# A change to a kernel

A Trainium2 kernel in Tile. Each change is traced through the code before it is run; then its result is given, and at the end why.

## The inputs

From the reference program:

~~~python
D_MODEL = 1024
BATCH = 1
SEQ = 512
DEPTH = 1
N_META = 16
HEAD_DIM = 64
SWA_Q_HEADS = D_MODEL // (2 * HEAD_DIM)
SWA_KV_HEADS = max(SWA_Q_HEADS // 4, 1)
SWA_GROUP = SWA_Q_HEADS // SWA_KV_HEADS
FOX_HEADS = D_MODEL // (2 * HEAD_DIM)
SWA_Q_W = SWA_Q_HEADS * HEAD_DIM
SWA_KV_W = SWA_KV_HEADS * HEAD_DIM
FOX_W = FOX_HEADS * HEAD_DIM
D_MIX = SWA_Q_W + FOX_W
OFF_QA = SWA_Q_W
OFF_KA = OFF_QA + SWA_KV_W
OFF_VA = OFF_KA + SWA_KV_W
OFF_QB = OFF_VA + FOX_W
OFF_KB = OFF_QB + FOX_W
OFF_VB = OFF_KB + FOX_W
D_PROJ = OFF_VB + FOX_HEADS
WINDOW = 128
BLOCK = 128
N_BUCKETS = 32
MAX_DISTANCE = 128
D_FF = -(-8 * D_MODEL // (3 * 256)) * 256
EPS = 1e-6
NEG_INF = -1e30
CHUNK = 64
A_HEADS = 8
A_DK = 128
A_DV = 128
A_QK = A_HEADS * A_DK
A_V = A_HEADS * A_DV
CONV_W = 4
CONV_CH = 2 * A_QK + A_V
B_HEADS = 8
B_DK = 128
B_DV = 128
B_K = B_HEADS * B_DK
B_V = B_HEADS * B_DV
IN_SPLITS = (A_QK, A_QK, A_V, A_HEADS, A_HEADS, A_V, B_K, B_V, B_K, B_V, D_MODEL, D_MODEL)
def setup_inputs(seed=0):
    out = dict(first_inputs(seed))
    for name, value in second_inputs(seed + 1).items():
        if name != "x":
            out[name + "_2"] = value
    return out
def setup_inputs(seed=0):
    import zlib
    import numpy as np
    out = dict(_drawn_inputs(seed))
    spreads = {}
    factors = {'sinks': 8.0,
     'norm1_2': 4.811,
     'a_onorm_2': 19.729,
     'b_lower_bound_2': 31.036,
     'b_onorm_2': 64.0,
     'norm2_2': 30.224,
     'final_norm_2': 8.08}
    for name, (base, spread) in spreads.items():
        noise = np.random.default_rng([zlib.crc32(name.encode()), seed]).standard_normal(out[name].shape)
        drawn = base * np.exp(spread * noise) if base else spread * noise
        out[name] = jnp.asarray(drawn.astype(out[name].dtype))
    for name, factor in factors.items():
        out[name] = (out[name] * factor).astype(out[name].dtype)
    return out
~~~

## The kernel

This version passes the check below. Parts that the changes do not touch are left out, as marked.

~~~python
from contextlib import ExitStack
import numpy as np
import concourse.bass as bass
import concourse.tile as tile
from concourse import mybir
from concourse._compat import with_exitstack
F32 = mybir.dt.float32
F32R = mybir.dt.float32r
BF16 = mybir.dt.bfloat16
I32 = mybir.dt.int32
U32 = mybir.dt.uint32
U8 = mybir.dt.uint8
AF = mybir.ActivationFunctionType
OP = mybir.AluOpType
AX = mybir.AxisListType
PSUM = bass.MemoryType.PSUM
P = 128
T = 512
NB = 4
D = 1024
KC = 8
NM = 16
TE = T + NM
DFF = 2816
NF = DFF // P
RAW = 3
WBUF = 3
FFB = 13
EARLY = 16
U0 = 22
UB = 6
AB = 5
NG = 24
TD = T - P
TB = 16
JG = 8
LEAD = 36
ATT = 3
V1 = ((0, 3), (3, 3), (6, 2))
PROJ1 = [("qa", 0), ("qa", 1), ("qb", 0), ("kb", 0), ("qb", 1), ("kb", 1), ("qa", 2), ("qa", 3), ("qb", 2), ("kb", 2), ("qb", 3), ("kb", 3)]
EPS = 1e-6
NEG = -1e30
TABLES = {"le": "natural_log_exp_and_others", "ex": "exp_and_others"}
class Driver:
    HOP = 180
    TABLE = 1400
    def __init__(self, nc):
        self.nc = nc
        self.slots, self.events, self.live = {}, {}, []
        self.eng = {e: 0.0 for e in "PADG"}
        self.dma, self.table = 0.0, None
    def tokens(self, **tags):
        for k, n in tags.items():
            self.slots[k] = self.slots.get(k, []) + [0.0] * n
    def add(self, g, prio, t=0.0, parent=None):
        r = dict(g=g, t=t, n=prio, parent=parent, kids=0, op=None, last=None)
        self.live.append(r)
        self.step(r)
    def when(self, r):
        op, t = r["op"], r["t"]
        k = op[0]
        if k in self.eng:
            if r["last"] == k:
                t -= self.HOP
            t = max(t, self.eng[k])
            return t + self.TABLE if len(op) > 2 and op[2] != self.table else t
        if k == "acq":
            s = self.slots[op[1]]
            return max(t, min(s)) if s else None
        if k == "wait":
            e = self.events.get(op[1])
            return None if e is None else max(t, e)
        if k == "fork":
            return None if r["kids"] else t
        return t
    def run(self, until=None):
        while self.live and not (until is not None and until in self.events):
            best = None
            for r in self.live:
                t = self.when(r)
                if t is not None and (best is None or (t, r["n"]) < best[:2]):
                    best = (t, r["n"], r)
            assert best is not None, [r["op"] for r in self.live]
            t, _, r = best
            op = r["op"]
            k = op[0]
            r["last"] = k
            if k in self.eng:
                if len(op) > 2 and op[2] != self.table:
                    self.table = op[2]
                    if op[2] in TABLES:
                        self.nc.scalar.preload_act_table_set(TABLES[op[2]])
                self.eng[k] = t + op[1]
                t += op[1] + self.HOP
            elif k == "dma":
                self.dma = max(self.dma, t) + op[1] / 380.0
                t = self.dma + 2000
            elif k == "acq":
                s = self.slots[op[1]]
                s.remove(min(s))
            r["t"] = t
            self.step(r)
    def step(self, r):
        while True:
            op = next(r["g"], None)
            if op is None:
                self.live.remove(r)
                p = r["parent"]
                if p is not None:
                    p["kids"] -= 1
                    p["t"] = max(p["t"], r["t"])
                return
            r["op"] = op
            if op[0] == "rel":
                self.slots[op[1]].append(r["t"])
            elif op[0] == "set":
                self.events[op[1]] = r["t"]
            elif op[0] == "spawn":
                self.add(op[1], op[2] if len(op) > 2 else r["n"], r["t"])
            else:
                if op[0] == "fork":
                    gens = list(op[1])
                    r["kids"] = len(gens)
                    for g in gens:
                        self.add(g, r["n"], r["t"], r)
                return
def act(n, table=None):
    return ("A", 190 + n * 0.833, table) if table else ("A", 190 + n * 0.833)
def vec(n):
    return ("D", 70 + n / 0.96)
def pool(n):
    return ("G", 120 + 2 * n)
def mm32(n, k=1):
    return ("P", k * 1.68 * max(n, 128))
def mmr(n, k=3):
    return ("P", k * 0.425 * n)
def mmt(k):
    return ("P", k * 110)
def g_dma(n, ev):
    yield "dma", n
    yield "set", ev
class Stream:
    def __init__(self, b):
        self.b, self.items, self.raw, self.out = b, [], {}, {}
    def add(self, key, src, w, eng="D"):
        self.items.append((key, src, w, eng))
    def loads(self):
        b = self.b
        for key, src, w, _ in self.items:
            yield "acq", "raw"
            self.raw[key] = b.t(b.wp, [P, 1024], F32, tag="raw", bufs=RAW)[:, :w]
            b.nc.sync.dma_start(self.raw[key], src)
            yield "spawn", g_dma(P * w * 4, ("raw", key))
    def splits(self):
        b = self.b
        for key, src, w, eng in self.items:
# ... lines 157 to 160 left out
            yield act(w)
            b.nc.scalar.copy(hi, raw)
            yield vec(w) if eng == "D" else pool(w)
            (b.nc.vector if eng == "D" else b.nc.gpsimd).tensor_sub(lo, raw, hi.bitcast(F32))
            yield "rel", "raw"
            yield "set", ("w", key)
    def get(self, key):
        yield "wait", ("w", key)
        return self.out.pop(key)
class Builder:
    def __init__(self, ctx, tc, ins, outs, dump=None):
        self.tc, self.nc, self.i, self.o = tc, tc.nc, ins, outs
        self.dumps = dump or {}
        self.n = 0
        self.keep = self.pool(ctx, "keep", 1)
        self.wp = self.pool(ctx, "wp", WBUF)
        self.sm = self.pool(ctx, "sm", 6)
        self.ps = ctx.enter_context(tc.tile_pool(name="ps", bufs=8, space=PSUM, reuse_waits="tile"))
# ... lines 179 to 182 left out
        self.d.tokens(raw=RAW, w=WBUF, pj=2, m=6, hg=0)
        self.xd = tc.dram_tile([T, D], F32, name="xd").rearrange("(b p) d -> p b d", p=P)
    def uid(self, s):
        self.n += 1
        return f"{s}_{self.n}"
    def t(self, pool, shape, dt=F32, tag=None, bufs=None, name=None):
        kw = {}
        if tag is not None:
            kw["tag"] = tag
        if bufs is not None:
            kw["bufs"] = bufs
        return pool.tile(shape, dt, name=self.uid(name or tag or "t"), **kw)
    def pool(self, stack, name, bufs=1, side=None):
        return stack.enter_context(self.tc.tile_pool(name=name, bufs=bufs, side=side, reuse_waits="tile"))
    def dump(self, name, ap, view=None):
        if name in self.dumps:
            d = self.dumps[name]
            if view:
                d = view(d)
            self.nc.sync.dma_start(d, ap)
    def bank(self):
        return self.t(self.ps, [P, 512], F32, tag="bk")
    def move(self, a, b, n):
        for _ in range(n):
            yield "acq", a
            yield "rel", b
    def consts(self):
        nc, k = self.nc, self.keep
        self.ident = k.tile([P, P], F32, name="ident", tag="ident")
        nc.gpsimd.memset(self.ident, 0.0)
        nc.gpsimd.affine_select(out=self.ident, in_=self.ident, compare_op=OP.not_equal, fill=1.0, base=0,
                                pattern=[[-1, P]], channel_multiplier=1)
        self.identb = k.tile([P, P], BF16, name="identb", tag="identb")
        nc.vector.tensor_copy(self.identb, self.ident)
        self.eps = k.tile([P, 1], F32, name="eps", tag="eps")
        nc.vector.memset(self.eps, EPS)
        self.one = k.tile([P, 1], F32, name="one", tag="one")
        nc.vector.memset(self.one, 1.0)
    def weights(self, upto):
        i, add = self.i, self.W.add
# ... lines 223 to 255 left out
    def weights_m(self, name, w, c0, n):
        for half in range(2):
            for c in range(c0, c0 + n, 2):
                k = min(2, c0 + n - c)
                self.W.add((name, half, c), w[half, c:c + k].rearrange("k p n -> p k n"), 512 * k)
    def split(self, raw, hi, lo):
        self.nc.scalar.copy(hi, raw)
        self.nc.vector.tensor_sub(lo, raw, hi.bitcast(F32))
    def split_tiles(self, pool, name, n, width=T, tag=None):
        return [self.t(pool, [P, n, width], F32R, name=name + u, tag=(tag or name) + u) for u in "hl"]
    def normed(self, width=T):
        self.hT = [t_[:, :, :width] for t_ in self.split_tiles(self.hTp, "hT", KC, TE)]
        return self.hT
    def mm3(self, out, a, b, start, stop):
        mm = self.nc.tensor.matmul
        mm(out, a[0], b[0], start=start, stop=False)
        mm(out, a[0], b[1], start=False, stop=False)
        mm(out, a[1], b[0], start=False, stop=stop)
    def g_mm(self, hT, w, ps):
        for kc in range(0, KC, 2):
            yield mmr(sum(c for _, _, c in ps), 6)
            for k in (kc, kc + 1):
                a = [t_[:, k * P:(k + 1) * P] for t_ in w]
                for p, o, c in ps:
                    self.mm3(p, a, [h[:, k, o:o + c] for h in hT], k == 0, k == KC - 1)
    def g_tiles(self, hT, keys, tag, norm, out, lead=3):
# ... lines 282 to 286 left out
        for half in range(2):
# ... lines 288 to 296 left out
        for k in keys[lead:]:
# ... lines 298 to 303 left out
            if g:
                yield "spawn", g, 2
    def rsqrt(self, out, ss, n):
        nc, np_ = self.nc, ss.shape[0]
        v = self.t(self.sm, [P, 2], F32, tag="rsq")[:np_]
        yield vec(1)
        nc.vector.tensor_scalar(v[:, 0:1], ss, 1.0 / n, EPS, OP.mult, OP.add)
        yield act(1, "le")
        nc.scalar.activation(out, v[:, 0:1], AF.Ln)
        yield act(1, "le")
        nc.scalar.activation(out, out, AF.Exp, scale=-0.5)
        yield vec(400)
        nc.vector.scalar_tensor_tensor(v[:, 1:2], out, out, v[:, 0:1], OP.mult, OP.mult)
        nc.vector.tensor_scalar(v[:, 1:2], v[:, 1:2], -0.5, 1.5, OP.mult, OP.add)
        nc.vector.tensor_mul(out, out, v[:, 1:2])
    def g_norm(self, pool_, xb, grow, hT, c0, ev, bufs, np_=P, keep=None):
        nc = self.nc
        y = self.t(pool_, [P, D], F32, tag="ny", bufs=bufs)[:np_]
        ss = self.t(self.sm, [P, 2], F32, tag="nss")[:np_]
        yield act(D)
        nc.scalar.activation(y, xb, AF.Square, accum_out=ss[:, 0:1])
        yield from self.rsqrt(ss[:, 1:2], ss[:, 0:1], D)
        yield vec(D)
        nc.vector.scalar_tensor_tensor(y, xb, ss[:, 1:2], grow[:np_], OP.mult, OP.mult)
        for half in range(2):
            yield "acq", "pj"
            p = self.bank()[:, :4 * np_].rearrange("p (c t) -> p c t", c=4)
            yield mmt(4)
            for c in range(4):
                nc.tensor.transpose(p[:, c, :], y[:, (4 * half + c) * P:(4 * half + c + 1) * P], self.ident[:np_, :np_])
            h, l = (t_[:, 4 * half:4 * half + 4, c0:c0 + np_] for t_ in hT)
            yield act(4 * np_)
            nc.scalar.copy(h, p)
            yield vec(4 * np_)
            nc.vector.tensor_sub(l, p, h.bitcast(F32))
            yield "rel", "pj"
        if keep is not None:
            yield pool(D)
            nc.gpsimd.tensor_copy(keep, y)
        yield "set", ev
    def row(self, pool, name, n=D):
        src = self.i[name]
        tl = pool.tile([P, n], F32, name="row_" + name, tag="row_" + name)
        self.nc.sync.dma_start(tl, bass.AP(tensor=src.tensor, offset=src.offset, ap=[[0, P], [1, n]]))
        return tl
    def g_out_proj(self, name, act, c0, n, outs, free=None):
        def mm(p, c, b, wt, u):
            self.mm3(p, act(c, b), [t_[:, u * 512:(u + 1) * 512] for t_ in wt], c == c0, c == c0 + n - 1)
        for half in range(2):
            ps, held = [None] * NB, []
            for c in range(c0, c0 + n, 2):
                k = min(2, c0 + n - c)
                wt = yield from self.W.get((name, half, c))
                if half and c >= c0 + n - 2 * WBUF:
                    held.append((c, k, wt))
                    continue
                for u in range(k):
                    yield "wait", (name, c + u)
                    for b in range(NB):
                        if ps[b] is None:
                            yield "acq", "m"
                            ps[b] = self.bank()
# ... lines 366 to 368 left out
            for b in range(NB):
                for c, k, wt in held:
                    yield mmr(512, 3 * k)
                    for u in range(k):
                        mm(ps[b], c + u, b, wt, u)
                    if b == NB - 1:
                        yield "rel", "w"
                yield "spawn", outs[half](b, ps[b]), 2
        yield "set", (name, "done")
    def residual(self, pool, post, src, pre, hT, ev, part=None):
        nc = self.nc
        gpost, gpre = self.row(pool, post), self.row(pool, pre)
        y0 = pool.tile([P, NB, 512], F32, name=self.uid("y0"), tag="y0") if part is None else part
        ss = pool.tile([P, NB, 4], F32, name=self.uid("pss"), tag="pss")
        xo = {}
        def half_in(b, p, half):
            y = y0[:, b, half * 512:(half + 1) * 512] if part is not None or half == 0 else p
            if part is not None:
                yield vec(512)
                nc.vector.tensor_add(y, y, p)
            elif half == 0:
                yield act(512)
                nc.scalar.copy(y, p)
            if y is not p:
                yield "rel", "m"
            yield act(512)
            junk = self.t(pool, [P, 512], F32, tag="pjunk", bufs=2)
            nc.scalar.activation(junk, y, AF.Square, accum_out=ss[:, b, half:half + 1])
            if half:
                return y
            yield "set", (ev, "half", b)
        def half0(b, p):
            yield from half_in(b, p, 0)
            if b < 2:
                yield from fetch(b)
        def fetch(b):
            xo[b] = self.t(pool, [P, D], F32, tag="pres", bufs=2)
            yield "dma", 4 * P * D
            nc.sync.dma_start(xo[b], src(b))
            yield "set", (ev, "src", b)
        def done(b, p):
            yield "wait", (ev, "half", b)
            y1 = yield from half_in(b, p, 1)
            yield vec(1)
            nc.vector.tensor_add(ss[:, b, 2:3], ss[:, b, 0:1], ss[:, b, 1:2])
            yield from self.rsqrt(ss[:, b, 3:4], ss[:, b, 2:3], D)
            yield "wait", (ev, "src", b)
            o = xo[b]
            for half, y in ((0, y0[:, b, :512]), (1, y1)):
                c = slice(half * 512, (half + 1) * 512)
                yield vec(1024)
                nc.vector.scalar_tensor_tensor(y, y, ss[:, b, 3:4], gpost[:, c], OP.mult, OP.mult)
                nc.vector.tensor_add(o[:, c], o[:, c], y)
                if half and part is None:
                    yield "rel", "m"
            nc.sync.dma_start(self.xd[:, b, :], o)
            yield "acq", "res"
            yield from self.g_norm(pool, o, gpre, hT, b * P, (ev, b), 2)
            yield "rel", "res"
            if b < 2:
                if b:
                    yield "wait", (ev, "src", 2)
                yield from fetch(b + 2)
        return half0, done
    def g_evac(self, eng, fn, n, tag, ev=None):
        yield act(n) if eng == "A" else vec(n)
        fn()
        if tag:
            yield "rel", tag
        if ev:
            yield "set", ev
    def log1pexp_neg_abs(self, pool_, z, np_, n, tag):
        nc = self.nc
        tl = lambda s: self.t(pool_, [np_, n], F32, tag=tag + s, bufs=1)
        e, u, c, l = tl("e"), tl("u"), tl("c"), tl("l")
        yield vec(n)
        nc.vector.scalar_tensor_tensor(e, z, -1.0, z, OP.mult, OP.max)
        yield act(n, "le")
        nc.scalar.activation(e, e, AF.Exp, scale=-1.0)
        yield vec(2 * n)
        nc.vector.tensor_scalar(u, e, 1.0, None, OP.add)
        nc.vector.scalar_tensor_tensor(c, u, -1.0, e, OP.add, OP.subtract)
        yield act(n, "le")
        nc.scalar.activation(l, u, AF.Ln)
        yield vec(10 * n)
# ... lines 454 to 457 left out
    def block1(self, s2):
        nc, tc, i, d = self.nc, self.tc, self.i, self.d
        xin = i["x"].rearrange("o (b p) d -> p (o b) d", p=P)
        view = lambda a: a.rearrange("o (b p) d -> p (o b) d", p=P)
        d.tokens(res=2)
        with ExitStack() as s1:
            mix = self.pool(s1, "mixp", 1, "right").tile([P, NB, D], F32, name="mix", tag="mix")
# ... lines 465 to 468 left out
            def g_split():
                for c in range(8):
                    yield "acq", "m"
                    p = self.bank()
                    yield mmt(4)
                    for b in range(NB):
                        nc.tensor.transpose(p[:, b * P:(b + 1) * P], mix[:, b, c * P:(c + 1) * P], self.ident)
                    yield "spawn", part(c, p)
            def part(c, p):
                yield act(T)
                nc.scalar.copy(mh[0][:, c, :], p)
                yield vec(T)
                nc.vector.tensor_sub(mh[1][:, c, :], p, mh[0][:, c, :].bitcast(F32))
                yield "rel", "m"
                yield "set", ("wo", c)
# ... lines 484 to 494 left out
        with ExitStack() as s1:
            pf = ff["pool"] = self.pool(s1, "ffp", 1, "right")
            part = pf.tile([P, NB, D], F32, name="ffpart", tag="ffpart")
# ... lines 498 to 510 left out
    def g_ffn(self, hT, ff):
        nc, i = self.nc, self.i
        at = {}
        def g_ff(j):
# ... lines 515 to 526 left out
            yield act(T)
            nc.scalar.copy(hi, sg)
            yield vec(T)
            nc.vector.tensor_sub(lo, sg, hi.bitcast(F32))
            yield "rel", "sg"
            yield "set", (("dn", j // (NF // 2)), j)
        def out(k, p, tag):
            at[k[1]] = p
            if k[1] >= NF:
                return g_ff(k[1] - NF)
        for g in range(2):
            r = range(g * NF // 2, (g + 1) * NF // 2)
            keys = [("gu", j + u) for j in r for u in (0, NF)]
            yield from self.g_tiles(hT, keys, "m", "n2", out, 0 if g else 3)
            if g:
                yield "set", "ff1"
                yield "wait", "ff1r"
            outs = [(lambda b, p, f=f: f(b, p)) for f in ff["outs"][g]]
            yield from self.g_out_proj(("dn", g), lambda c, b: [t_[:, b * P:(b + 1) * P] for t_ in ff[c]], r[0], len(r), outs)
            for _ in r:
                yield "rel", "ff"
    def attention(self, mix, xin):
        nc, tc, i, d = self.nc, self.tc, self.i, self.d
        with ExitStack() as sa:
            d.tokens(xb=2)
            pa = self.pool(sa, "b1a")
            tl = lambda shape, name, dt=F32: pa.tile(shape, dt, name=name, tag=name)
            fz = tl([8, TE], "fz")
            hT = self.normed(TE)
            with ExitStack() as sx:
                px = self.pool(sx, "b1x")
                rows = []
                def grow():
                    if not rows:
                        rows.append(self.row(px, "ln_pre_mix"))
                    return rows[0]
                for b in range(NB + 1):
                    d.add(self.g_load_norm(px, xin[:, b, :] if b < NB else i["meta_tokens"], grow, hT, NM + b * P if b < NB else 0,
                                           P if b < NB else NM, ("n1", b)), 1)
                qa = tl([P, 4, T], "qa")
                ka = tl([P, NB, 2 * P + NM], "ka")
                qb = tl([66, 8, T], "qb")
                kb = tl([66, 8, TE], "kb")
                v = tl([P, NB + 1, 640], "v")
                vm = tl([64, 3, 256], "vm")
                cmask = tl([P, P], "cmask", BF16)
                nc.gpsimd.memset(cmask, 0.0)
                nc.gpsimd.affine_select(out=cmask, in_=cmask, compare_op=OP.is_ge, fill=NEG, base=0, pattern=[[-1, P]], channel_multiplier=1)
                nc.gpsimd.memset(vm, 0.0)
                nc.gpsimd.memset(qb[64:66], 1.0)
                nc.gpsimd.memset(kb[64:66], 1.0)
                d.add(self.W.splits(), 6)
                d.add(self.W.loads(), 7)
                d.add(self.g_proj1(hT, fz, qa, ka, qb, kb, v, vm), 5)
                for b in range(NB + 1):
                    d.run(until=("n1", b))
            with ExitStack() as s:
                d.add(self.g_forget(self.pool(s, "b1f"), fz, qb, kb), 2)
                self.aw = pw = self.pool(s, "swa")
                sink = pw.tile([P, 2, 2, 2], F32, name="sink", tag="sink")
                src = i["sinks_p"]
                nc.sync.dma_start(sink.rearrange("p a b c -> p (a b c)"), bass.AP(tensor=src.tensor, offset=src.offset, ap=[[0, P], [1, 8]]))
                d.tokens(att=ATT, bias=5, ssc=4, fsc=3, two=1, pT=4)
                d.add(self.g_swa(sink.rearrange("p a b c -> p a (b c)"), qa, ka, v, vm, mix), 3)
                d.add(self.g_fox(cmask, qb, kb, v, vm, mix), 4)
                for g in range(2):
                    for b in range(NB):
                        d.run(until=("swa", g, b))
                        d.run(until=("fox", g, b))
    def g_load_norm(self, pool_, src, grow, hT, c0, np_, ev, keep=None, put=None):
        yield "acq", "xb"
        xb = self.t(pool_, [P, D], F32, tag="xb", bufs=2)[:np_]
        yield "dma", 4 * D * np_
        self.nc.sync.dma_start(xb, src)
        if put is not None:
            self.nc.sync.dma_start(put, xb)
        yield from self.g_norm(pool_, xb, grow(), hT, c0, ev, 2, np_, keep)
        yield "rel", "xb"
    def g_proj1(self, hT, fz, qa, ka, qb, kb, v, vm):
        nc, i, W = self.nc, self.i, self.W
        HS = ((0, NM + 2 * P), (NM + 2 * P, 2 * P))
        blk = lambda b: (P, NM + b * P) if b < NB else (NM, 0)
        def part(w, k0, n, b, ps, ci):
            np_, c0 = blk(b)
            yield "wait", ("n1", b)
            if ps[b] is None:
                yield "acq", "m"
                ps[b] = self.bank()
            yield mmr(320, 3 * n)
            for u in range(n):
                kc = k0 + u
                self.mm3(ps[b][:np_, :320], [t_[:, kc, c0:c0 + np_] for t_ in hT],
                         [t_[:, u * 320:(u + 1) * 320] for t_ in w], kc == 0, kc == KC - 1)
        for ci in range(2):
            ps, ws = [None] * (NB + 1), {}
            if ci == 0:
                for b in range(NB - 1):
                    for k0, n in V1:
                        if k0 not in ws:
                            ws[k0] = yield from W.get(("v", ci, k0))
                        yield from part(ws[k0], k0, n, b, ps, ci)
            for k0, n in V1:
                w = ws.get(k0) or (yield from W.get(("v", ci, k0)))
                for b in range(NB + 1) if ci else (NB - 1, NB):
                    yield from part(w, k0, n, b, ps, ci)
                yield "rel", "w"
            for b in range(NB + 1):
                np_ = P if b < NB else NM
                yield "spawn", self.g_evac("D", lambda b=b, ci=ci, np_=np_, p=ps[b]: nc.vector.tensor_copy(
                    v[:np_, b, ci * 320:(ci + 1) * 320], p[:np_, :320]), 320, "m", ("v", ci, b)), 2
        yield "spawn", self.g_vm(v, vm)
        bf = self.keep.tile([8, 1], F32, name="bf", tag="bf")
        nc.sync.dma_start(bf, i["b_forget_c"])
# ... lines 640 to 649 left out
        def halves(k):
            w = yield from W.get(k)
            yield "acq", "pj"
            yield "acq", "pj"
            ps = [self.bank() for _ in HS]
            yield from self.g_mm(hT, w, [(p[:, :c], o, c) for p, (o, c) in zip(ps, HS)])
            yield "rel", "w"
            return ps
# ... lines 658 to 661 left out
                def evka(u, p=ps):
                    if u == 0:
                        nc.vector.tensor_copy(ka[:, :, :NM], p[0][:, None, :NM].to_broadcast([P, NB, NM]))
                        nc.scalar.copy(ka[:, 0, NM:NM + P], p[0][:, NM:NM + P])
                        nc.vector.tensor_copy(ka[:, 1:3, NM:NM + P], c2(p[0], NM))
                        nc.scalar.copy(ka[:, 1, NM + P:], p[0][:, NM + P:NM + 2 * P])
                    else:
                        nc.vector.tensor_copy(ka[:, 3, NM:NM + P], p[1][:, :P])
                        nc.scalar.copy(ka[:, 2:4, NM + P:], c2(p[1], 0))
# ... lines 671 to 677 left out
                    def evk(p=ps[u], j=j, o=o, c=c):
                        for hf in range(2):
                            nc.vector.tensor_copy(kb[0:64, 2 * j + hf, o:o + c], p[64 * hf:64 * hf + 64, :c])
# ... lines 681 to 690 left out
                def ev(p=p, j=j):
                    for hf in range(2):
                        nc.scalar.activation(qb[0:64, 2 * j + hf, :], p[64 * hf:64 * hf + 64, :], AF.Copy, scale=0.125)
            yield "spawn", self.g_evac("A", ev, T if nm == "qa" else 2 * T, "pj", k), 2
        yield from self.move("pj", "m", 2)
    def g_vm(self, v, vm):
        for b in range(2):
            yield "wait", ("v", b, NB)
        yield "dma", 10000
        for g in range(3):
            for hh in range(4):
                c = 64 * (hh % 2) if g == 0 else P + 256 * (g - 1) + 64 * hh
                self.nc.sync.dma_start(vm[NM * hh:NM * (hh + 1), g, 64 * hh:64 * hh + 64], v[:NM, NB, c:c + 64])
        yield "set", "vm"
# ... lines 705 to 718 left out
    def g_heads(self, ev, g, b, heads, v, vm, mix, sink=None):
# ... lines 720 to 864 left out
    def block2_setup(self, s):
        nc, i = self.nc, self.i
        k = self.b2 = self.pool(s, "b2")
        tl = lambda shape, name, dt=F32: k.tile(shape, dt, name=name, tag=name)
# ... lines 869 to 880 left out
        with ExitStack() as s2:
            st = self.pool(s2, "b2s").tile([P, 15 * P], I32, name="sib", tag="sib")
# ... lines 883 to 893 left out
    def g_gates(self, hT):
        nc, i, k = self.nc, self.i, self.b2
        tl = lambda shape, name, dt=F32: k.tile(shape, dt, name=name, tag=name)
# ... lines 897 to 944 left out
    def block2_begin(self):
        self.front, self.gate = {}, {}
        self.d.tokens(fg=2, fh=2, nr=1, hnr=1, gt=2)
        self.d.add(self.g_proj2(self.hT), 8)
    NAMES = ("q", "k", "v", "ga", "f", "bq", "gb", "vT")
# ... lines 950 to 952 left out
        def out(k, p, tag):
            return self.g_front(k[1], k[2], p, tag)
# ... lines 955 to 965 left out
        slots = iter([(t_, n) for t_, n in (("fg", 4), ("fh", 3), ("fg", 4), ("fh", 3), ("x", 2))])
# ... lines 967 to 986 left out
    def g_ba(self, p):
        nc = self.nc
        s = self.b2.tile([16, T], F32, name="bas", tag="bas")
        yield act(T)
        nc.scalar.copy(s, p[:16, :])
        self.pba = p[:, :64].rearrange("p (b c) -> p b c", b=NB)
        yield mmt(4)
        for b in range(NB):
            nc.tensor.transpose(self.pba[:, b, :], s[:, b * P:(b + 1) * P], self.ident[:16, :16])
        yield "set", "ba"
        yield from self.move("m", "hg", 2)
    def g_gate(self, k, nm, p):
        g = self.gate[k[1:]] = self.t(self.pf, [P, T], F32, tag="fr" + nm if nm != "sig" else nm, bufs=1 if nm == "vT" else 2)
        yield act(T, "sig")
        self.nc.scalar.activation(g, p, AF.Sigmoid)
        yield "rel", "pj"
        yield "set", k
# ... lines 1004 to 1041 left out
    def g_mul(self, c, s, ev):
        yield pool(T)
        self.nc.gpsimd.tensor_mul(c, c, s)
        yield "rel", "gt"
        yield "set", ev
    def g_inv_rms(self, pool_, x, scale, tag, bank, extra=0.0):
        nc = self.nc
        sq = self.t(pool_, [P, T], F32, tag=tag)
# ... lines 1050 to 1060 left out
        return sq
    def g_finish(self, pool_, o, bank, gain, gate, tag, done, ev):
        nc = self.nc
        r = yield from self.g_inv_rms(pool_, o, 1.0 / P, tag, bank)
# ... lines 1065 to 1073 left out
        yield "set", ev
    def g_gdn(self, pool_):
        yield "wait", "gates"
        for h in range(8):
            for nm in ("q", "k", "v"):
                yield "wait", (h, nm)
            yield from self.g_gdn1(pool_, h)
    def g_gdn1(self, pool_, h):
# ... lines 1082 to 1088 left out
        R = {}
        def g_unit(x, extra):
            r = yield from self.g_inv_rms(pool_, x, 1.0, "nq" if x is q else "nk", "m", extra)
            yield vec(T)
            nc.vector.tensor_mul(x, x, r)
# ... lines 1094 to 1131 left out
        def g_qk():
            yield "acq", "m"
            p = self.bank()
            yield mm32(P, 4)
            for b in range(NB):
                nc.tensor.matmul(blk(p, b), blk(k, b), blk(q, b), start=True, stop=True)
            aq = R["aq"] = tl("aq")
            yield vec(T)
            nc.vector.tensor_mul(aq, p, R["du"])
            yield "rel", "m"
            yield pool(T)
            nc.gpsimd.tensor_mul(R["db"], q, R["db"])
# ... lines 1144 to 1224 left out
        S = None
        for b in range(NB):
# ... lines 1227 to 1245 left out
            if b < NB - 1:
# ... lines 1247 to 1252 left out
                S = S2
# ... lines 1254 to 1256 left out
        yield "spawn", self.g_finish(pool_, po, "m", self.aon, fr["ga"], "nr", ("fg", "nr"), ("o", 0, h))
    def g_hgrn(self, pool_):
        yield "wait", "gates"
        for h in range(8):
            for nm in ("f", "bq", "vT"):
                yield "wait", (h, nm)
            yield from self.g_hgrn1(pool_, h)
    def g_hgrn1(self, pool_, h):
# ... lines 1265 to 1290 left out
        F = f
        off = {}
        def g_take(pa, lv):
            mk = self.lvT[:, 7 if lv < 0 else lv, None, :].to_broadcast([P, NB, P])
            yield vec(T)
            nc.vector.copy_predicated(v4(aT), mk, v4(pa))
            yield "rel", "hg"
            yield "set", (h, "aT", lv)
        for lv in range(-1, 9):
# ... lines 1300 to 1333 left out
            if lv < 7:
                F2 = tl("F%d" % (lv % 2), (P, 256))[:, :nb]
                nc.vector.tensor_mul(F2, Fv[:, :, 0], Fv[:, :, 1])
                F = F2
# ... lines 1338 to 1347 left out
        yield "acq", "hnr"
        yield "spawn", self.g_finish(pool_, po, "hg", self.bon, fr["gb"], "nr", ("fh", "hnr"), ("o", 1, h))
    def block2(self):
        nc, tc, i, d = self.nc, self.tc, self.i, self.d
        with ExitStack() as s1:
            self.op, self.outs = self.pool(s1, "o"), []
            self.pf = self.pool(s1, "front")
            with ExitStack() as s2:
                pg, ph = self.pool(s2, "gdn"), self.pool(s2, "hgrn")
                d.tokens(vT=1, ls=2)
                d.events["heads"] = 0.0
                d.add(self.g_gates(self.hT), 1)
# ... lines 1360 to 1364 left out
            oh, ol = self.pool(s1, "oh").tile([P, 16, T], F32R, name="oh", tag="oh"), {}
            def g_split():
                for n, (o, (_, u, h)) in enumerate(self.outs):
                    yield "acq", "ls"
                    hi = oh[:, 8 * u + h, :]
                    ol[(u, h)] = lo = self.t(self.op, [P, T], F32R, tag="o", bufs=18)
                    yield act(T)
                    nc.scalar.copy(hi, o)
                    yield "spawn", g_low(lo, o, hi, ("os", u, h))
            def g_low(lo, o, hi, ev):
                yield vec(T)
                nc.vector.tensor_sub(lo, o, hi.bitcast(F32))
                yield "rel", "ls"
                yield "set", ev
            d.add(g_split(), 2)
            d.add(self.move("hg", "m", 2), 0)
            d.run(until="proj2")
            m2 = self.normed()
            d.add(self.g_branch(oh, ol, m2), 4)
            d.add(self.g_out_proj("wo2", lambda c, b: [t_[:, c, b * P:(b + 1) * P] for t_ in m2], 0, KC, self.wo2_outs()), 5)
            for j in range(KC):
                d.run(until=("wo2", j))
        self.sb2.close()
        if "mix2" in self.dumps:
            self.nc.sync.dma_start(self.dumps["mix2"], m2[0].bitcast(F32))
    def wo2_outs(self):
        nc, r = self.nc, {}
        def half0(b, p):
            yield "wait", "pr2"
            if "xs" not in r:
                r["xs"] = xs = self.pr2.tile([P, NB, D], F32, name="xs", tag="xs")
                r["g"] = self.row(self.pr2, "norm2")
                for b_ in range(NB):
                    nc.sync.dma_start(xs[:, b_, :], self.xd[:, b_, :])
            xs = r["xs"]
            yield "dma", 4 * P * D
            yield vec(512)
            nc.vector.tensor_add(xs[:, b, :512], xs[:, b, :512], p)
            yield "rel", "m"
            yield "set", ("x2", "half", b)
        def done(b, p):
            yield "wait", ("x2", "half", b)
            xs = r["xs"]
            yield vec(512)
            nc.vector.tensor_add(xs[:, b, 512:], xs[:, b, 512:], p)
            yield "rel", "m"
            nc.sync.dma_start(self.xd[:, b, :], xs[:, b, :])
            yield "acq", "res"
            yield from self.g_norm(self.pr2, xs[:, b, :], r["g"], self.hT, b * P, ("n4", b), 2, keep=None if b else self.h2t)
            yield "rel", "res"
        return half0, done
    def g_branch(self, oh, ol, m2):
        for j in range(KC):
            for u in range(2):
                w = yield from self.W.get(("br", j, u))
                yield "acq", "m"
                p = self.bank()
                for kc in range(KC):
                    yield "wait", ("os", u, kc)
                    yield mmr(T)
                    self.mm3(p, [t_[:, kc * P:(kc + 1) * P] for t_ in w], (oh[:, 8 * u + kc, :], ol[(u, kc)]), kc == 0, kc == KC - 1)
                yield "rel", "w"
                yield "spawn", self.g_mix(j, u, p, m2), 2
    def g_mix(self, j, u, p, m2):
        nc = self.nc
# ... lines 1430 to 1445 left out
    def peer_order(self):
        o, u = [("pq", j) for j in range(4)], 0
        for h in range(2, 8):
            o += [("u", u), ("u", u + 1), ("pq", 2 * h), ("pq", 2 * h + 1)]
            u += 2
        o += [("u", j) for j in range(u, LEAD)]
        for j in range(P):
            if j + LEAD < P:
                o.append(("u", j + LEAD))
            o.append(("v", j))
        return o
    def peer(self, shT):
        nc, tc, i, d = self.nc, self.tc, self.i, self.d
        gd = tc.dram_tile([TD // TB, P, P, TB], F32, name="gdense")
        d.tokens(qt=2, sc=2, ts=2, hg=0, hgb=LEAD + 1, gu=4, gs=2, ab=AB, tr=2, wd=2, gtb=2)
        with ExitStack() as s:
            pk = self.pool(s, "pk")
            if self.hT is None:
                self.hT = self.split_tiles(pk, "pT", KC)
                self.h2t = pk.tile([P, D], F32, name="h2t", tag="h2t")
            bs = pk.tile([P, NB, 8, 16], F32, name="bs", tag="bs")
            ei = pk.tile([P, NB, 8, 16], F32, name="ei", tag="ei")
# ... lines 1468 to 1482 left out
            with ExitStack() as sr:
                self.rt = self.pool(sr, "rt", 1, "right")
                self.sk = self.rt.tile([P, 16, P], F32, name="sk", tag="sk")
                nc.sync.dma_start(self.sk, i["sub_keys_t"])
                self.io50 = self.rt.tile([P, 16, 50], F32, name="io50", tag="io50")
# ... lines 1488 to 1494 left out
            ex = pk.tile([P, NB, P], I32, name="ex", tag="ex")
            idx = pk.tile([P, 2, NB, P], F32, name="idx", tag="idx")
            x0 = pk.tile([P, D], F32, name="x0", tag="x0")
# ... lines 1498 to 1515 left out
    def peer_norm(self):
        self.d.events["pr2"] = 0.0
# ... lines 1518 to 1520 left out
        def out(k, p, tag):
            return self.g_scores(k[1], p, tag)
# ... lines 1523 to 1566 left out
    def g_gelu(self, j, p):
        yield "wait", "hg"
        yield "acq", "hgb"
        yield act(TD, "gelu")
        h = self.hq[j] = self.t(self.pk, [P, TD], F32, tag="hg", bufs=LEAD + 1)
        self.nc.scalar.activation(h, p, AF.Gelu)
        yield "rel", "pj"
        yield "set", ("u", j)
# ... lines 1575 to 1604 left out
    def top16(self, pool, s, vals, idx, n):
        nc, bl = self.nc, range(NB)
        s2 = self.t(pool, [P, NB, n], F32, tag=f"s2_{n}", bufs=1)
        for b in bl:
            nc.vector.max(vals[:, b, 0:8], s[:, b, :])
        for b in bl:
            nc.vector.match_replace(s2[:, b, :], vals[:, b, 0:8], s[:, b, :], -3.0e38)
        for b in bl:
            nc.vector.max(vals[:, b, 8:16], s2[:, b, :])
        for b in bl:
            nc.vector.max_index(idx[:, b, 0:8], vals[:, b, 0:8], s[:, b, :])
            nc.vector.max_index(idx[:, b, 8:16], vals[:, b, 8:16], s2[:, b, :])
# ... lines 1617 to 1657 left out
    def g_times(self, oh, c, ev):
        yield pool(800)
        self.nc.gpsimd.tensor_mul(oh, oh, c)
        yield "set", ("oh",) + ev
    def take(self, ohs, b, ei, h):
        yield "wait", ("oh", h, b)
        yield vec(800)
        self.nc.vector.reduce_sum(ei[:, b, h, :], ohs[b], axis=AX.X)
    def g_peer_gates(self, pool_, bs, ei, ex, idx):
        nc = self.nc
        sh = [P, NB, 8, 16]
        den = pool_.tile([P, NB, 8], F32, name="den", tag="den")
        it = pool_.tile([P, NB, P], I32, name="it", tag="it")
# ... lines 1671 to 1685 left out
        yield "set", "gate"
    def g_dense_gates(self, pool_, gate, idx, gd):
        nc = self.nc
        tl = lambda tag, shape, dt=F32, bufs=2: self.t(pool_, list(shape), dt, tag=tag, bufs=bufs)
# ... lines 1690 to 1719 left out
    def g_one(self, oa, io, c, tr, ev):
        nc = self.nc
        yield act(P)
        nc.scalar.activation(oa[:, 0, :], io, AF.Square, bias=tr[:, 3, c:c + 1])
        yield act(P)
        nc.scalar.activation(oa[:, 0, :], oa[:, 0, :], AF.Relu, scale=tr[:, 4, c:c + 1], bias=tr[:, 2, c:c + 1])
        yield "set", ("one",) + ev
    def g_two(self, ob, io, c, tr, ev):
        yield pool(2 * P)
        self.nc.gpsimd.tensor_scalar(ob[:, 3, :], io, tr[:, 1, c + 3:c + 4], None, OP.is_equal)
        yield "set", ("two",) + ev
# ... lines 1731 to 1754 left out
    def g_gt(self, gd, gts):
        for g in range(P // JG):
            yield "acq", "gtb"
            gts[g] = t_ = self.t(self.dn, [P, TD // TB, JG, TB], F32, tag="gt", bufs=2)
            self.nc.sync.dma_start(t_, gd[:, :, g * JG:(g + 1) * JG, :].rearrange("g p j t -> p g j t"))
            yield "spawn", g_dma(P * TD * JG * 4, ("gt", g))
# ... lines 1761 to 1779 left out
    def gather(self, h2, gate, ex, idx, x0):
        nc, i, pk = self.nc, self.i, self.pk
        hc = pk.tile([P, P], F32, name="hc", tag="hc")
        e2 = pk.tile([P, P], I32, name="e2", tag="e2")
# ... lines 1784 to 1800 left out
        def uses():
            e2f = pk.tile([P, P], F32, name="e2f", tag="e2f")
# ... lines 1803 to 1807 left out
            for k in range(P):
                yield "wait", ("gu", k)
                t_ = buf.pop(k)
                yield vec(D)
                nc.vector.scalar_tensor_tensor(t_, t_, 1.0, h2, OP.mult, OP.mult, accum_out=hc[:, k:k + 1])
                yield "rel", "gu"
            yield act(P, "gelu")
# ... lines 1815 to 1817 left out
            for k in range(P, 2 * P):
                yield "wait", ("gu", k)
                t_ = buf.pop(k)
                yield vec(D)
                nc.vector.scalar_tensor_tensor(x0, t_, hc[:, k - P:k - P + 1], x0, OP.mult, OP.add)
                yield "rel", "gu"
            yield "set", ("acc", 0)
        return (loads(), 8), (uses(), 9)
    def g_last(self, b, x0, g, ov):
        nc = self.nc
        if b:
            yield "wait", ("vt", 110)
            yield "acq", "gu"
            x = self.t(self.pk, [P, D], F32, tag="gu", bufs=4)
            yield "dma", 4 * P * D
            nc.sync.dma_start(x, self.xd[:, b, :])
        else:
            x = x0
        yield "wait", ("acc", b)
        ss = self.t(self.sm, [P, 4], F32, tag="nss4")
        for half in range(2):
            xb = x[:, half * 512:(half + 1) * 512]
            if b:
                p = self.acc[b - 1][half]
                yield vec(512)
                nc.vector.tensor_add(xb, xb, p)
            else:
                yield "acq", "pj"
                p = self.bank()
            yield act(512)
            nc.scalar.activation(p, xb, AF.Square, accum_out=ss[:, half:half + 1])
        yield vec(1)
        nc.vector.tensor_add(ss[:, 2:3], ss[:, 0:1], ss[:, 1:2])
        yield from self.rsqrt(ss[:, 3:4], ss[:, 2:3], D)
        yield vec(D)
        nc.vector.scalar_tensor_tensor(x, x, ss[:, 3:4], g, OP.mult, OP.mult)
        nc.sync.dma_start(ov[:, b, :], x)
    def fake(self, grow, ev, hT, keep=None):
        d = self.d
        d.tokens(xb=2, res=2)
        with ExitStack() as s:
            p = self.pool(s, "fk")
            g = self.row(p, grow)
            xin = self.i["x"].rearrange("o (b p) d -> p (o b) d", p=P)
            d.add(self.W.splits(), 6)
            d.add(self.W.loads(), 7)
            for b in range(NB):
                d.add(self.g_load_norm(p, xin[:, b, :], lambda: g, hT, b * P, P, (ev, b), None if b else keep, self.xd[:, b, :]), 1)
            for b in range(NB):
                d.run(until=(ev, b))
@with_exitstack
def tile_kernel(ctx: ExitStack, tc: tile.TileContext, ins, outs, dump=None, upto=99):
# ... lines 1870 to 1876 left out
    if upto in (1, 99):
        b.block1(b.sb2)
    elif upto == 2:
        b.block2_setup(b.sb2)
        b.fake("norm1_2r", "n3", b.normed())
        b.block2_begin()
    if upto == 1:
        b.d.live, b.sb2 = [], b.sb2.close()
# ... lines 1885 to 1888 left out
    if upto == 3:
        p = b.pool(ctx, "pT")
        b.hT = b.split_tiles(p, "pT", KC)
        b.h2t = p.tile([P, D], F32, name="h2t", tag="h2t")
# ... lines 1893 to 1896 left out
def stationary(w):
    k, n = w.shape
    return w.reshape(k // P, P, n // P, P).transpose(2, 1, 0, 3).reshape(n // P, P, k)
def moving(w):
    k, n = w.shape
    return w.reshape(k // P, P, 2, 512).transpose(2, 0, 1, 3)
def t5_buckets(d):
    n = np.maximum(d, 0).astype(np.int32)
    nf = np.maximum(n, 1).astype(np.float32)
    large = 16 + (np.log(nf / np.float32(16)) / np.float32(np.log(128 / 16)) * np.float32(16)).astype(np.int32)
    return np.where(n < 16, n, np.minimum(large, 31))
# ... lines 1908 to 1936 left out
    tiles = [col(n, h) for h in range(8) for n in (0, 1, 2, 5, 6, 8, 9, 7)]
# ... lines 1938 to 1958 left out
_OUTS = [((1, T, D), "float32")]
def kernel(**inputs):
# ... lines 1961 to 1964 left out
    for name, arr in layout({k: np.asarray(v) for k, v in inputs.items()}).items():
        arrays[f"in_{name}_dram"] = arr
        ins[name] = nc.dram_tensor(f"in_{name}_dram", arr.shape, mybir.dt.from_np(arr.dtype), kind="ExternalInput").ap()
    outs = [nc.dram_tensor(f"out_{n}_dram", s, mybir.dt.from_np(np.dtype(dt)), kind="ExternalOutput").ap()
# ... lines 1969 to 1974 left out
~~~

## The check

Each version is built for the chip and then run in the instruction-level simulator with its race detector on. The run must end, and the outputs must be finite and agree with the reference within bounds. A version can fail by a data race, a semaphore race, a deadlock, NaN or inf, wrong values, a read of memory that it has not written, or a refusal by the build. The simulator fills memory that was never written with NaN and refuses most reads of bytes that still belong to an earlier tile. Tile gives a tile its slot at its first write; tiles of one tag take their slots in the order in which the code first writes them, while other ready work may be reordered; a deadlock over slots is found when the kernel is built.

## Change 1, to the kernel above

~~~diff
--- before.py
+++ after.py
@@ -35,6 +35,7 @@
 TB = 16
 JG = 8
 LEAD = 36
+XB = 2
 ATT = 3
 V1 = ((0, 3), (3, 3), (6, 2))
 PROJ1 = [("qa", 0), ("qa", 1), ("qb", 0), ("kb", 0), ("qb", 1), ("kb", 1), ("qa", 2), ("qa", 3), ("qb", 2), ("kb", 2), ("qb", 3), ("kb", 3)]
@@ -130,6 +131,7 @@
     return ("D", 70 + n / 0.96)
 def pool(n):
     return ("G", 120 + 2 * n)
+pool_ = pool
 def mm32(n, k=1):
     return ("P", k * 1.68 * max(n, 128))
 def mmr(n, k=3):
@@ -378,26 +380,33 @@
     def residual(self, pool, post, src, pre, hT, ev, part=None):
         nc = self.nc
         gpost, gpre = self.row(pool, post), self.row(pool, pre)
-        y0 = pool.tile([P, NB, 512], F32, name=self.uid("y0"), tag="y0") if part is None else part
+        y = pool.tile([P, NB, D], F32, name=self.uid("y0"), tag="y0") if part is None else part
         ss = pool.tile([P, NB, 4], F32, name=self.uid("pss"), tag="pss")
         xo = {}
         def half_in(b, p, half):
-            y = y0[:, b, half * 512:(half + 1) * 512] if part is not None or half == 0 else p
-            if part is not None:
+            c = slice(half * 512, (half + 1) * 512)
+            yc = y[:, b, c]
+            junk = self.t(pool, [P, 512], F32, tag="pjunk", bufs=2)
+            if part is None:
+                yield act(512)
+                nc.scalar.activation(junk, p, AF.Square, accum_out=ss[:, b, half:half + 1])
                 yield vec(512)
-                nc.vector.tensor_add(y, y, p)
-            elif half == 0:
+                nc.vector.tensor_mul(yc, p, gpost[:, c])
+                yield "rel", "m"
+            else:
+                yield vec(512)
+                nc.vector.tensor_add(yc, yc, p)
+                yield "rel", "m"
                 yield act(512)
-                nc.scalar.copy(y, p)
-            if y is not p:
-                yield "rel", "m"
-            yield act(512)
-            junk = self.t(pool, [P, 512], F32, tag="pjunk", bufs=2)
-            nc.scalar.activation(junk, y, AF.Square, accum_out=ss[:, b, half:half + 1])
-            if half:
-                return y
-            yield "set", (ev, "half", b)
+                nc.scalar.activation(junk, yc, AF.Square, accum_out=ss[:, b, half:half + 1])
+                yield "spawn", gain(b, half, yc, gpost[:, c])
+            yield "set", (ev, "half", b, half)
+        def gain(b, half, yc, g):
+            yield pool_(512)
+            nc.gpsimd.tensor_mul(yc, yc, g)
+            yield "set", (ev, "gain", b, half)
         def half0(b, p):
+            yield ("A", 0, "le")
             yield from half_in(b, p, 0)
             if b < 2:
                 yield from fetch(b)
@@ -407,20 +416,18 @@
             nc.sync.dma_start(xo[b], src(b))
             yield "set", (ev, "src", b)
         def done(b, p):
-            yield "wait", (ev, "half", b)
-            y1 = yield from half_in(b, p, 1)
+            yield "wait", (ev, "half", b, 0)
+            yield from half_in(b, p, 1)
             yield vec(1)
             nc.vector.tensor_add(ss[:, b, 2:3], ss[:, b, 0:1], ss[:, b, 1:2])
             yield from self.rsqrt(ss[:, b, 3:4], ss[:, b, 2:3], D)
             yield "wait", (ev, "src", b)
+            if part is not None:
+                for half in range(2):
+                    yield "wait", (ev, "gain", b, half)
             o = xo[b]
-            for half, y in ((0, y0[:, b, :512]), (1, y1)):
-                c = slice(half * 512, (half + 1) * 512)
-                yield vec(1024)
-                nc.vector.scalar_tensor_tensor(y, y, ss[:, b, 3:4], gpost[:, c], OP.mult, OP.mult)
-                nc.vector.tensor_add(o[:, c], o[:, c], y)
-                if half and part is None:
-                    yield "rel", "m"
+            yield vec(D)
+            nc.vector.scalar_tensor_tensor(o, y[:, b, :], ss[:, b, 3:4], o, OP.mult, OP.add)
             nc.sync.dma_start(self.xd[:, b, :], o)
             yield "acq", "res"
             yield from self.g_norm(pool, o, gpre, hT, b * P, (ev, b), 2)
@@ -548,7 +555,7 @@
     def attention(self, mix, xin):
         nc, tc, i, d = self.nc, self.tc, self.i, self.d
         with ExitStack() as sa:
-            d.tokens(xb=2)
+            d.tokens(xb=XB)
             pa = self.pool(sa, "b1a")
             tl = lambda shape, name, dt=F32: pa.tile(shape, dt, name=name, tag=name)
             fz = tl([8, TE], "fz")
@@ -559,6 +566,7 @@
                 def grow():
                     if not rows:
                         rows.append(self.row(px, "ln_pre_mix"))
+                        d.dma += 4 * P * D / 380
                     return rows[0]
                 for b in range(NB + 1):
                     d.add(self.g_load_norm(px, xin[:, b, :] if b < NB else i["meta_tokens"], grow, hT, NM + b * P if b < NB else 0,
@@ -595,7 +603,7 @@
                         d.run(until=("fox", g, b))
     def g_load_norm(self, pool_, src, grow, hT, c0, np_, ev, keep=None, put=None):
         yield "acq", "xb"
-        xb = self.t(pool_, [P, D], F32, tag="xb", bufs=2)[:np_]
+        xb = self.t(pool_, [P, D], F32, tag="xb", bufs=XB)[:np_]
         yield "dma", 4 * D * np_
         self.nc.sync.dma_start(xb, src)
         if put is not None:
@@ -1390,6 +1398,7 @@
     def wo2_outs(self):
         nc, r = self.nc, {}
         def half0(b, p):
+            yield ("A", 0, "le")
             yield "wait", "pr2"
             if "xs" not in r:
                 r["xs"] = xs = self.pr2.tile([P, NB, D], F32, name="xs", tag="xs")
@@ -1854,7 +1863,7 @@
         nc.sync.dma_start(ov[:, b, :], x)
     def fake(self, grow, ev, hT, keep=None):
         d = self.d
-        d.tokens(xb=2, res=2)
+        d.tokens(xb=XB, res=2)
         with ExitStack() as s:
             p = self.pool(s, "fk")
             g = self.row(p, grow)
~~~

### Trace

1. Hunks in order.
- Constants: `XB = 2` is new.
- Module level: `pool_ = pool` is placed after the cost function `pool`.
- `residual`: the local tile tagged "y0" grows from [P, NB, 512] to [P, NB, D] when `part is None`.
- `half_in`: new order of square, gain multiply and `rel "m"`. The `pjunk` tile() call moves up. Events become `(ev, "half", b, half)`.
- `gain`: new generator that multiplies on GpSimd.
- `half0`: new `yield ("A", 0, "le")`.
- `done`: new waits, and one `scalar_tensor_tensor` over D columns replaces four instructions.
- `attention`, `g_load_norm`, `fake`: 2 becomes `XB`.
- `grow`: `d.dma += 4 * P * D / 380`.
- `wo2_outs.half0`: new `yield ("A", 0, "le")`.

2. Names. `residual(self, pool, ...)` shadows `pool` with a tile pool, so a plain `pool(512)` would call the wrong object. The new code calls `pool_(512)`. Does any enclosing scope rebind `pool_`? The parameters of `residual` are pool, post, src, pre, hT, ev and part, and those of `gain` are b, half, yc and g. Neither has `pool_`, so the module alias is found and gives ("G", 120 + 1024). `act` and `vec` are not shadowed here, since `g_out_proj` is the one with a parameter `act`. `gain` is defined after `half_in` in the same body, but `half_in` runs only after `residual` returns, so the closure cell is filled. Module functions `g_load_norm` and `g_norm` have their own parameter `pool_`, which hides the alias harmlessly, and `g_norm` still finds the global `pool(D)`.

3. `part is None`, b = 0, half 0. `p` is a PSUM bank with the finished 512 columns. ScalarE does `activation(junk, p, AF.Square, accum_out=ss[:, 0, 0:1])`, then VectorE does `tensor_mul(yc, p, gpost[:, c])` into y[:, 0, 0:512]. Then `rel "m"`. Is the bank given up while one of its two readers is still to be recorded? Both instructions are emitted before the `rel`, and a later bank tile that takes this slot depends on both accessors at its first write. ScalarE and VectorE reading one bank at once would be a collision by the Trainium skill's PSUM page. The bank is one Tile tensor and same-bank accesses by two engines within it are serialized by the bank tracker, so they do not overlap.
The multiply has a single PSUM tensor input, and its output is fp32 in SBUF, which is legal.

4. b = 0, half 1. c = 512:1024 and yc = y[:, 0, 512:1024]. With the old width of 512 this slice would be empty or out of bounds, but the tile is now [P, NB, D]. For b = 3 the last slice ends at 1024 of row 3, inside the tile. Thus all eight (b, half) regions are written exactly once before `done` reads y[:, b, :]. Half 0 is guaranteed by `yield "wait", (ev, "half", b, 0)`, whose event is set after the multiply is emitted. Half 1 is emitted by the `yield from` in `done` itself. So no NaN read arises.

5. `part` given. `tensor_add(yc, yc, p)` on VectorE, `rel "m"`, Square of yc into junk on ScalarE, then `spawn gain`. Could the GpSimd multiply be emitted before the Square and spoil the sum of squares? The spawn is yielded after the Square call, and `step` starts `gain` only up to its first op. The multiply therefore comes later in trace order, and Tile records a WAR against the Square. `done` waits for `(ev, "gain", b, half)` for both halves when `part is not None`, so both multiplies precede the final instruction in the trace and the RAW edge goes GpSimd to VectorE. The operands yc and gpost are both SBUF, so GpSimd touches no PSUM. The earlier contents of `part` come from lines left out, and the old code read the same slices with the same add, so those reads have not moved to other bytes.

6. Do the driver's waits close? The spawned `gain` has an op "G" that is always available, and it then sets its event; nothing it needs is a token. The old event `(ev, "half", b)` is no longer set. The printed waiters are the one in `done`, now changed, and `("x2", "half", b)` in `wo2_outs`, which has its own setter. Lines 484 to 494 and 498 to 510 are left out and may hold waits; nothing printed points to one on the old name.
Tokens: per bank one "m" is acquired in `g_out_proj` and one is released in `half_in`, in both branches. Before, half 1 with `part is None` released in `done`; that release is removed together with its block. The count over 8 banks is 8 acquires and 8 releases.

7. Final arithmetic. Old: y·r·gpost, added to o. New: `scalar_tensor_tensor(o, y[:, b, :], ss[:, b, 3:4], o, OP.mult, OP.add)` gives (y·gpost)·r + o. The sum of squares uses p, or yc before the gain, so r is unchanged. The result differs by rounding only. The output aliases in1 at identical addresses and with the same pattern. Two SBUF tensor inputs exclude the 2-port modes, whose overlap rule would matter, and both start at partition 0. The store to `self.xd` and `g_norm` follow and read o after this write.

8. `pjunk`, bufs = 2. The tile() call now stands before a yield, so more than two pjunk tiles may have been named without a write. Does this take a slot too early? The slot is given at the first write, which is the Square itself, and each pjunk tile has that one write as its only access. Each release depends on that Square alone, and ScalarE runs them in order. No cycle can form through this tag. `y` and `ny` in `g_norm` already follow the call-then-yield form under the "res" tokens.

9. `pres`. `fetch(0)` and `fetch(1)` come from `half0`; `fetch(b + 2)` comes after `g_norm` in `done`, with b = 1 waiting on src 2. `done(0)` needs src 0 and its own halves. The write order 0, 1, 2, 3 holds, with at most two live tiles. The change adds gain waits before o is used, and these do not depend on any pres tile.

10. `yield ("A", 0, "le")`. In `run` the op has length 3, so if the table differs, `preload_act_table_set` is called with "natural_log_exp_and_others". Could a later Gelu or Sigmoid then run on the wrong table? The coroutines that use them yield their own table just before the activation, so the driver's state is changed again, and for names outside `TABLES` no preload is issued, just as before after any `rsqrt`. The skill's ScalarE page says the compiler places a load before each activation that needs one, and that cheap functions are in every set, which covers Square and the copies. In `wo2_outs` the op comes before the wait for "pr2" and holds nothing new.

11. `d.dma += 4 * P * D / 380` adds about 1380 to a float that only models time. It shifts choice order among generators. The dependences are rebuilt from whatever order is emitted, and the tokens still bound live tiles. `XB` is 2 everywhere that 2 stood, token and bufs alike.

12. Space. "y0" grows from 8192 to 16384 bytes per partition, 8 KiB more, in the pool used for the attention residual. The visible parts near it are raw 12 KiB, split weights 24, hT about 33, mix 16, mh 32 and the residual tiles about 44, near 161 KiB. Other tiles are in lines left out, so the total cannot be formed. The visible part leaves good room below about 208 KiB.

13. Weighing. Every changed access is ordered by a Tile dependence, and every wait has a printed setter. The riskiest new access is the in-place GpSimd multiply on yc, between the Square and the fused update; it is closed by the spawn placed after the Square and by `yield "wait", (ev, "gain", b, half)`. What remains is the unprinted SBUF total with 8 KiB added, and a possible hidden wait on the renamed event. The forecast is a pass.

Verdict before the run: it passes the check (chance of passing: 86 in 100).

### Result

The version passed the check.

## Why change 1 passed

A near version deadlocked:

~~~text
DeadlockException: Deadlock detected!
Tile raw_35_222 (needed by I-223, InstDMACopy from kernel.py::153) is waiting for a slot of tag 'raw' of pool 'wp' (bufs=3); all of that tag's slots are held by raw_15_132, raw_16_134, raw_17_136.
Tile ny_13_130 (needed by I-164, InstActivation from kernel.py::325) is waiting for a slot of tag 'ny' of pool 'b1x' (bufs=2); all of that tag's slots are held by ny_10_126, ny_7_122.
If the tiles on a line above must be live at the same time, raise bufs= for their tag or give some of them another tag.
  line 1972, in kernel: with tile.TileContext(nc) as tc:
~~~

From that version to this one (the hunks that bear on the fault; 4 others are left out):

~~~diff
--- before.py
+++ after.py
@@ -36,5 +36,5 @@
 JG = 8
 LEAD = 36
-XB = 4
+XB = 2
 ATT = 3
 V1 = ((0, 3), (3, 3), (6, 2))
~~~

The easiest break is in the input norms. `g_load_norm` takes `yield "acq", "xb"` before its load and gives it back only after `g_norm`, so `d.tokens(xb=XB)` is the number of norms the driver can interleave. Each norm writes one `ny` tile, passed as `bufs` 2, and reads it until its last transposes. With `XB = 2` at most two `ny` tiles are in use in the emitted order, so a third norm's Square is emitted only after the first user's transposes.

The near version has `XB = 4`. Its message shows `ny_13` (needed by I-164, an InstActivation) waiting on pool `b1x`, bufs=2, with `ny_7` and `ny_10` holding both slots. Likely that Square was emitted on ScalarE ahead of activations which the two holders still needed (their rsqrt steps or `nc.scalar.copy(h, p)`), and ScalarE runs in order. The `raw_35` line is likely a consequence.

The deciding rule, that a tag's first writers must not outrun its slots on an engine that issues in the order written (under `manual_schedule`) while the holders of those slots still need later work there, comes from the message and the code. The residual rewrite lies in another pool, and its operands and waits close as traced. The build refused the near version, so no program reaches a chip.

The trace in hindsight. Step 11 decided it, with "`XB` is 2 everywhere that 2 stood, token and bufs alike", but it never tied the token to `ny`, whose two slots are the real limit.

Step 8 is false in "`y` and `ny` in `g_norm` already follow the call-then-yield form under the "res" tokens": in `attention` and `fake` the guard is "xb"; "res" guards only the calls from `residual` and `wo2_outs`. Step 2 is false in "Module functions `g_load_norm` and `g_norm`": both are `Builder` methods.

Step 12 recounts to 161 KiB, but the split weight and mh sizes rest on left-out lines; step 6 left hidden waits open. The pass settles both doubts: space sufficed and the run ended.

To carry over. When a change makes a driver token count a constant, compare it with the `bufs` of every tag written between its acquire and release, not only the tag whose `bufs` shares the constant.
